# A change to a kernel

A Trainium2 kernel in raw Bass. Each change is traced through the code before it is run; then its result is given, and at the end why.

## The inputs

From the reference program:

~~~python
D_MODEL = 1024
BATCH = 1
SEQ = 1024
DEPTH = 1
DEC_BATCH = 8
DEC_SEQ = 16
PAST_LEN = 512
CHUNK = 64
RMS_EPS = 1e-6
L2_EPS = 1e-6
A_HEADS = 8
A_HEAD_DIM = 64
A_WIDTH = A_HEADS * A_HEAD_DIM
A_PREV_CHUNKS = 8
A_REACH = A_PREV_CHUNKS * CHUNK
A_BAND = A_REACH + CHUNK
MAX_REL = 128
B_HEADS = 4
B_DK = 128
B_DV = 128
B_KW = B_HEADS * B_DK
B_VW = B_HEADS * B_DV
B_CONV_CH = 2 * B_KW + B_VW
CONV_WIDTH = 4
D_FF = 4 * D_MODEL
IN_SPLIT_SIZES = (A_WIDTH, A_WIDTH, A_WIDTH, B_CONV_CH, B_VW, B_HEADS, B_HEADS, D_MODEL, D_MODEL)
IN_COLS = sum(IN_SPLIT_SIZES)
kernel_name = "hybrid_chunkband_attn_gated_deltanet_step"
_drawn_inputs = setup_inputs
def setup_inputs(seed: int = 0) -> dict:
    key = jax.random.key(seed)
    ks = jax.random.split(key, 24)
    f32 = jnp.float32
    cache_len = min(A_REACH, PAST_LEN)
    def nrm(k, shape, scale):
        return jax.random.normal(k, shape, f32) * scale
    def gain(k, shape):
        return 1.0 + 0.02 * jax.random.normal(k, shape, f32)
    return {
        'x_prompt': nrm(ks[0], (BATCH, SEQ, D_MODEL), 1.0),
        'x_sample': nrm(ks[1], (DEC_BATCH, DEC_SEQ, D_MODEL), 1.0),
        'cache_attn_k': nrm(ks[2], (DEPTH, DEC_BATCH, cache_len, A_HEADS, A_HEAD_DIM), 1.0),
        'cache_attn_v': nrm(ks[3], (DEPTH, DEC_BATCH, cache_len, A_HEADS, A_HEAD_DIM), 1.0),
        'state_conv': nrm(ks[4], (DEPTH, DEC_BATCH, CONV_WIDTH - 1, B_CONV_CH), 1.0),
        'state_delta': nrm(ks[5], (DEPTH, DEC_BATCH, B_HEADS, B_DK, B_DV), B_DK ** -0.5),
        'norm_mix_pre': gain(ks[6], (DEPTH, D_MODEL)),
        'w_in': nrm(ks[7], (DEPTH, D_MODEL, IN_COLS), D_MODEL ** -0.5),
        'rel_bias': nrm(ks[8], (DEPTH, A_HEADS, 2 * MAX_REL + 1), 0.2),
        'conv_w': nrm(ks[9], (DEPTH, CONV_WIDTH, B_CONV_CH), CONV_WIDTH ** -0.5),
        'a_log': jnp.log(jax.random.uniform(ks[10], (DEPTH, B_HEADS), f32, 1.0, 16.0)),
        'dt_bias': nrm(ks[11], (DEPTH, B_HEADS), 0.1),
        'delta_norm_w': gain(ks[12], (DEPTH, B_DV)),
        'w_proj_a': nrm(ks[13], (DEPTH, A_WIDTH, D_MODEL), A_WIDTH ** -0.5),
        'w_proj_b': nrm(ks[14], (DEPTH, B_VW, D_MODEL), B_VW ** -0.5),
        'w_out': nrm(ks[15], (DEPTH, D_MODEL, D_MODEL), D_MODEL ** -0.5),
        'norm_mix_post': gain(ks[16], (DEPTH, D_MODEL)),
        'norm_mlp_pre': gain(ks[17], (DEPTH, D_MODEL)),
        'w_up': nrm(ks[18], (DEPTH, D_MODEL, D_FF), D_MODEL ** -0.5),
        'w_down': nrm(ks[19], (DEPTH, D_FF, D_MODEL), D_FF ** -0.5),
        'norm_mlp_post': gain(ks[20], (DEPTH, D_MODEL)),
    }
def setup_inputs(seed=0):
    import zlib
    import numpy as np
    out = dict(_drawn_inputs(seed))
    spreads = {}
    factors = {'dt_bias': 3.915,
     'delta_norm_w': 37.28,
     'norm_mix_post': 10.265,
     'norm_mlp_pre': 37.399,
     'norm_mlp_post': 64.425,
     'rel_bias': 6.114,
     'cache_attn_k': 3.377}
    for name, (base, spread) in spreads.items():
        noise = np.random.default_rng([zlib.crc32(name.encode()), seed]).standard_normal(out[name].shape)
        drawn = base * np.exp(spread * noise) if base else spread * noise
        out[name] = __import__('jax').numpy.asarray(drawn.astype(out[name].dtype))
    for name, factor in factors.items():
        out[name] = (out[name] * factor).astype(out[name].dtype)
    return out
~~~

## The kernel

This version passes the check below. Parts that the changes do not touch are left out, as marked.

~~~python
import math
from contextlib import ExitStack
import concourse.bass as bass
from concourse import mybir
ALU = mybir.AluOpType
ACT = mybir.ActivationFunctionType
AX = mybir.AxisListType
F32 = mybir.dt.float32
F32R = mybir.dt.float32r
P = 128
D = 1024
DC = D // P
TP = 1024
NB, TS = 8, 16
T = TP + NB * TS
NT = T // P
NPT = TP // P
TG, NTG = 384, T // 384
AH, AD = 8, 64
AW = AH * AD
REACH = 512
NR = 128
HB, DK = 4, 128
CW = 4
CONV = 3 * HB * DK
# ... lines 26 to 33 left out
LEVELS = (1, 2, 4, 8, 16, 32)
WRING = 2
# ... lines 36 to 43 left out
def sems(env, tag, *names):
    made = [env.nc.alloc_semaphore(name=f"{tag}_{n}") for n in names]
    env.sems += made
    return made
def clear_sems(env):
    env.nc.clear_and_free_semaphores(env.sems)
    env.nc.all_engine_barrier()
    env.sems = []
def weight_pipe(env, tag, memory):
    w = Env()
    w.raw, w.hi, w.lo = memory
    w.landed = sems(env, tag, *[f"w_landed{i}" for i in range(WRING)])
    w.hi_made, w.lo_made, w.prod = sems(env, tag, "w_hi_made", "w_lo_made", "prod")
    return w
def slab_memory(env, tag, c):
    return [[c.enter_context(env.nc.sbuf_tensor(f"{tag}_{kind}{i}", [P, DC, P], dt)) for i in range(WRING)]
            for kind, dt in (("w_raw", F32), ("w_hi", F32R), ("w_lo", F32R))]
def load_slab(sp, w, i, s, src):
    sp.wait_ge(w.lo_made, 2 * i + s + 1)
    sp.dma_start(w.raw[s][:, :, :], src).then_inc(w.landed[s], 16)
def split_hi(act, w, i, s, last=None):
    act.wait_ge(w.landed[s], 16 * i + 16)
    act.wait_ge(*(last or (w.prod, NTG * (2 * i + s + 1))))
    act.activation(w.hi[s][:, :, :], w.raw[s][:, :, :], ACT.Copy).then_inc(w.hi_made, 1)
# ... lines 68 to 82 left out
def stage_norm_in(env):
    nc, I = env.nc, env.inp
    squared, rooted, inv, scaled, turned, gained, hi_made, lo_made, const, st_turned, st_copied, vec, gain_in = sems(
        env, "n", "squared", "rooted", "inv", "scaled", "turned", "gained", "hi_made", "lo_made",
        "const", "st_turned", "st_copied", "vec", "gain_in")
    xl = sems(env, "n", *[f"x_landed{t}" for t in range(NT)])
    RING = 4
    with ExitStack() as c:
# ... lines 91 to 96 left out
        st = c.enter_context(nc.sbuf_tensor("n_state", [NB * (CW - 1), CONV], F32))
        ps = [c.enter_context(nc.psum_tensor(f"n_ps{i}", [P, 4, P], F32)) for i in range(RING)]
# ... lines 99 to 108 left out
        def split(act, g):
            act.wait_ge(gained, g + 1)
            act.activation(out_of(env.x_hi, g), h[:, g % RING, :, :], ACT.Copy).then_inc(hi_made, 1)
        def gain(dve, g):
            dve.wait_ge(turned, g + 1)
# ... lines 114 to 124 left out
        def _(sp):
# ... lines 126 to 135 left out
            sp.dma_start(st[:, :], I["state_conv"].rearrange("l b w c -> (l b w) c")).then_inc(vec, 16)
# ... lines 137 to 223 left out
        def _(pe):
            pe.wait_ge(const, 3)
            for g in range(2 * NT):
# ... lines 227 to 233 left out
                last.then_inc(turned, 1)
# ... lines 235 to 239 left out
def stage_in_proj(env):
    nc, I = env.nc, env.inp
    with ExitStack() as c:
        w = env.w_in_pipe
        free, out_s0, out_s1, ab_made, conv_in, conv_y, conv_c, silued, ab_hi, ab_lo, tail, halo = sems(
            env, "i", "free", "sent0", "sent1", "ab_made", "conv_in", "conv_y", "conv_c", "silued",
            "ab_hi", "ab_lo", "tail", "halo")
        ab_rows, ab_read, gated, gact = sems(env, "i", "ab_rows", "ab_rows_read", "gates_dve", "gates_act")
# ... lines 248 to 252 left out
        at = env.arena
# ... lines 254 to 258 left out
        st = [staged(f"i_out{i}", [P, T]) for i in range(2)]
# ... lines 260 to 262 left out
        ps = [c.enter_context(nc.psum_tensor(f"i_ps{i}", [P, 512], F32)) for i in range(6)]
        ab_row = staged("i_ab_row", [2 * HB, T])
        at_, sp_m, sp_e = (staged(f"i_{name}", [P, 2 * NT, 2]) for name in ("at", "sp_m", "sp_e"))
        pab = c.enter_context(nc.psum_tensor("i_pab", [P, 2 * NT, 2 * HB], F32))
# ... lines 267 to 273 left out
        def _(sp):
# ... lines 275 to 279 left out
            for dst, row, sem in ((env.v, 2 * AW, env.v_in), (env.q, 0, env.qk_in), (env.k, AW, env.qk_in)):
# ... lines 281 to 295 left out
        def store(act, i, s):
            act.dma_start(env.proj[bass.ds((2 * i + s) * P, P), :], st[s][:, :]).then_inc(sent[s], 16)
        @block.scalar
        def _(act):
            act.wait_ge(ab_land, 16)
            act.activation(wab_hi[:, :, :], wab[:, :, :], ACT.Copy).then_inc(ab_hi, 1)
# ... lines 302 to 319 left out
            with act.Fori(NA // 2, NZ // 2) as i:
                for s in range(2):
# ... lines 322 to 325 left out
                    act.activation(st[s][:, :], y[s][:, :], ACT.Silu).then_inc(silued, 1)
# ... lines 327 to 337 left out
        def _(dve):
# ... lines 339 to 345 left out
            for g in range(NTG):
                dve.tensor_copy(ab_row[:, g * TG:(g + 1) * TG], ps[g][0:2 * HB, 0:TG]).then_inc(ab_read, 1)
            dve.wait_ge(ab_made, 1)
            for x in range(2):
                part = slice(64 * x, 64 * x + 64)
                src = pab[part, :, :].rearrange("i n (k q x) -> i x n k q", k=2, x=2)
                dve.tensor_copy(env.ab[part, :, :, :], src[:, x, :, :, :]).then_inc(tail, 1)
# ... lines 353 to 367 left out
            def plain(a, b):
                with dve.Fori(a, b) as i:
                    for s in range(2):
                        dve.wait_ge(sent[s], 16 * i + 16)
                        for g in range(NTG):
                            m = 3 * (2 * i + s) + g
                            dve.wait_ge(prod, m + 1 + CREDIT)
                            dve.tensor_copy(st[s][:, g * TG:(g + 1) * TG],
                                            ps[3 * s + g][:, 0:TG]).then_inc(free, 1)
            plain(0, NA // 2)
            dve.wait_ge(halo, 2)
            with dve.Fori(NA // 2, NZ // 2) as i:
                for s in range(2):
# ... lines 381 to 386 left out
                    for g in range(NTG):
                        m = 3 * (2 * i + s) + g
                        dve.wait_ge(prod, m + 1 + CREDIT)
                        if g < NTG - 1:
                            dve.tensor_copy(rp[s][:, hist + g * TG:hist + (g + 1) * TG],
                                            ps[3 * s + g][:, 0:TG]).then_inc(free, 1)
                        else:
                            rest = TP - g * TG
                            dve.tensor_copy(rp[s][:, hist + g * TG:hist + TP],
                                            ps[3 * s + g][:, 0:rest]).then_inc(conv_in, 1)
# ... lines 397 to 401 left out
                    dve.tensor_copy(env.conv_tail[:, bass.ds(cc, 1), 0:hist],
                                    rp[s][:, TP:TP + hist].unsqueeze(1)).then_inc(tail, 1)
                    dve.tensor_copy(env.conv_tail[:, bass.ds(cc, 1), hist:].rearrange("p a (b w) -> p (a b) w", w=hist),
                                    rs[s][:, :, TS:TS + hist]).then_inc(tail, 1)
# ... lines 406 to 426 left out
        def _(pe):
            pe.sem_inc(prod, CREDIT)
            pe.wait_ge(ab_lo, 1)
            for g in range(NTG):
                k = 0
                for cc in range(DC):
                    for a, b in ((wab_hi, env.x_lo), (wab_lo, env.x_hi), (wab_hi, env.x_hi)):
                        last = pe.matmul(ps[g][0:2 * HB, 0:TG], a[:, cc, :], b[:, cc, g * TG:(g + 1) * TG],
# ... lines 435 to 438 left out
            for n in range(2 * NT):
                first = TP + 64 * n if n < 2 else 64 * (n - 2)
                for x in range(2):
                    last = pe.matmul(pab[64 * x:64 * x + 64, n, :], ab_row[:, first:first + 64],
                                     env.ident[0:2 * HB, 0:2 * HB], start=True, stop=True)
            last.then_inc(ab_made, 1)
            with pe.Fori(0, HALF) as i:
                for s in range(2):
                    pe.wait_ge(w.lo_made, 2 * i + s + 1 + WRING)
                    for g in range(NTG):
                        m = 3 * (2 * i + s) + g
                        pe.wait_ge(free, m + 1)
                        last = slab_products(pe, w, s, env.x_hi, env.x_lo, ps[3 * s + g][:, 0:TG],
                                             range(DC), slice(g * TG, (g + 1) * TG))
                        last.then_inc(prod, 1)
def stage_attention(env):
    nc, I, O_ = env.nc, env.inp, env.out
    SC = AD ** -0.5
    KEYS = 5 * P
    STEP = AH + 1
    NU = NPT * STEP
    SR = 5
    HIST = CW - 1
    ROWS = (NB + 1) * HIST
    k_l0, v_l0, k_l1, v_l1 = sems(env, "a", "k_cache_landed0", "v_cache_landed0", "k_cache_landed1",
                                  "v_cache_landed1")
    k_landed, v_landed = (k_l0, k_l1), (v_l0, v_l1)
    rb_in, ext_out, hank_in, sb_in, picked = sems(env, "a", "rb_in", "ext_out", "hank_in", "sb_in", "picked")
    far_made, = sems(env, "a", "far_made")
    ext_made, pre_made, pre_a, pre_d, bias_made, saved = sems(
# ... lines 469 to 476 stand in the diff
        q, k, v = env.q, env.k, env.v
        vt = sb("v_tok", [P, NT, AW])
        k_out = nc.alloc_sbuf_tensor_at("a_k_out", [P, NT - NPT // 2, AW], F32, offset=env.ob_at)
        tail_out = nc.alloc_sbuf_tensor_at("a_tail_out", [ROWS, CONV], F32,
                                           offset=env.ob_at + 4 * (NT - NPT // 2) * AW)
        bias = sb("bias", [P, AH, KEYS])
        FAR = KEYS - 2 * P
        bias_s = sb("bias_s", [P, REACH + TS])
        bias_own = sb("bias_own", [P, 2 * P - TS])
        rb = sb("rb", [AH, 2 * NR + 1])
        spare = env.ob_at + 4 * (NT - NPT // 2) * AW + 4 * CONV
        ext = nc.alloc_sbuf_tensor_at("a_ext", [AH, 3 * P], F32, offset=spare)
        so = nc.alloc_sbuf_tensor_at("a_stream_out", [P, P], F32, offset=spare + 12 * P)
        assert spare + 16 * P <= env.tail_at
        kc = [sb(f"k_cache{i}", [P, 4, AW]) for i in range(2)]
        vc = [sb(f"v_cache{i}", [P, 4, AW]) for i in range(2)]
        kt = [sb(f"k_cache_t{i}", [P, 4, REACH]) for i in range(2)]
        hank = kt[0][:, :, :].rearrange("p a b -> p (a b)").rearrange("p (h m) -> p h m", m=2 * P)
        qd = [sb(f"q_diag{i}", [P, 4, 2 * TS]) for i in range(2)]
        late = env.c_at + 4 * CC * 256
        s = [sb(f"s{i}", [P, KEYS]) if i < 3 else nc.alloc_sbuf_tensor_at(
            f"a_s{i}", [P, KEYS], F32, offset=late + 4 * KEYS * (i - 3)) for i in range(SR)]
# ... lines 499 to 508 stand in the diff
        PRE = ([("v", t) for t in range(NT)] + [("k", t) for t in range(NPT // 2, NT)]
               + [("tail", t) for t in range(CC // 4)] + [("bias", t) for t in range(AH // 2)])
        NPRE = len(PRE)
        banks = [S[0][:, 0:512], S[0][:, 512:1024], S[1][:, 0:512], S[1][:, 512:1024]]
        def prompt(u):
            return u % STEP < AH
        def stream(b):
            return b * STEP + AH
        def keys_of(u):
# ... lines 518 to 536 stand in the diff
            sp.wait_ge(ext_made, 2)
            sp.dma_start(scratch, ext[:, :]).then_inc(ext_out, 16)
            sp.wait_ge(ext_out, 16)
# ... lines 540 to 551 stand in the diff
                load_k(b)
                load_v(b)
            sp.wait_ge(pre_d, (NPRE) // 2)
            sp.wait_ge(pre_a, (NPRE + 1) // 2)
            for a, ts in ((0, TP), (P, 0)):
                sp.dma_start(env.c0[:, :, a:a + P], env.proj[3 * AW:3 * AW + CONV, ts:ts + P].rearrange(
                    "(c p) t -> p c t", p=P)).then_inc(env.c_in, 16)
            for h in range(AH):
                sp.dma_start(bias_s[h * TS:(h + 1) * TS, FAR:], bias[0:TS, h, FAR:FAR + P + TS]).then_inc(sb_in, 16)
            half = NPT // 2
            for name, src in (("k", k_out[:, 0:half, :]), ("v", vt[:, half:NPT, :])):
                sp.dma_start(O_[f"prompt_{name}"].rearrange("l a (t p) h d -> p (l a t) (h d)", p=P),
                             src).then_inc(saved, 16)
            for name, src in (("k", k_out[:, half, :]), ("v", vt[:, NPT, :])):
                sp.dma_start(O_[f"sample_{name}"].rearrange("l b t h d -> (l b t) (h d)"),
                             src).then_inc(saved, 16)
            sp.dma_start(O_["prompt_conv"].rearrange("l a w c -> (l a w) c"),
                         tail_out[0:HIST, :]).then_inc(saved, 16)
            sp.dma_start(O_["sample_conv"].rearrange("l b w c -> (l b w) c"),
                         tail_out[HIST:ROWS, :]).then_inc(saved, 16)
            for b in range(2, NB):
                load_k(b)
                load_v(b)
            sp.wait_ge(saved, 16 * 6)
            sp.wait_ge(env.c_in, 32)
        @block.gpsimd
        def _(pool):
# ... lines 579 to 584 left out
            for x in range(2):
                part = slice(64 * x, 64 * x + 64)
                step(pool.tensor_copy(env.cumc[part, :, :], env.cum[part, :, part]))
                step(pool.tensor_copy(env.levc[part, :, :], env.level[part, :, part]))
                step(pool.tensor_copy(env.identc[part, :], env.ident[part, part]))
                step(pool.tensor_copy(env.sel[:, x, :].rearrange("p (k q) -> p k q", q=2),
                                      env.ident[:, :].rearrange("p (q x r) -> p x r q", q=2, x=2)[:, x, 0:2, :]))
# ... lines 592 to 598 left out
            pool.wait_ge(sb_in, 16 * AH)
            pool.tensor_copy(bias_s[:, 0:FAR], bc(bias_s[:, FAR], 1, FAR)).then_inc(far_made, 1)
        def pre_read(eng, n, copy, sem):
            kind, t = PRE[n]
            eng.wait_ge(pre_made, n + 1)
            bank = banks[n % 4]
            if kind == "v":
                dst, src = vt[:, t, :], bank
            elif kind == "k":
                dst, src = k_out[:, t - NPT // 2, :], bank
            elif kind == "tail":
                dst, src = tail_out[:, t * 512:(t + 1) * 512], bank[0:ROWS, :]
            else:
                dst, src = bias[:, 2 * t:2 * t + 2, FAR:], bank.rearrange("p (h m) -> p h m", h=2)
            copy(dst, src).then_inc(sem, 1)
        @block.scalar
# ... lines 615 to 643 stand in the diff
                    if st >= SR:
                        act.wait_ge(r_made, st - SR + 1)
                    x = s[st % SR][:, 0:n]
                    act.activation(x, x, ACT.Exp, scale=-1.0, bias=nmax[:, st % SR:st % SR + 1],
                                   accum_out=rsum[:, st % SR:st % SR + 1]).then_inc(p_made, 1)
        @block.vector
        def _(dve):
            dve.wait_ge(rb_in, 16)
            dve.tensor_scalar(ext[:, 0:2 * P], rb[:, 1:2 * NR + 1], 1.0 / SC, None, ALU.mult).then_inc(ext_made, 1)
            dve.tensor_scalar(ext[:, 2 * P:3 * P], rb[:, 2 * NR:2 * NR + 1].to_broadcast([AH, P]), 1.0 / SC, None, ALU.mult
                              ).then_inc(ext_made, 1)
            for i in range(2):
                dve.memset(qd[i][:, :, :], 0.0).then_inc(qd_made, 1)
            dve.memset(bias_own[:, :], NEG).then_inc(bias_made, 1)
            for n in range(1, NPRE, 2):
                pre_read(dve, n, dve.tensor_copy, pre_d)
            dve.wait_ge(pre_a, (NPRE + 1) // 2)
            dve.wait_ge(pre_d, NPRE // 2)
            dve.memset(bias[0:64, :, KEYS - 64:], NEG).then_inc(bias_made, 1)
            dve.wait_ge(bias_made, 2)
            n_qd = 2
            def soft(u):
                r = u % SR
# ... lines 667 to 673 stand in the diff
                    b, h, n, _ = keys_of(u)
                    W = n * P
                    if n > 2:
                        dve.wait_ge(far_made, 1)
                    dve.tensor_tensor_reduce(x[:, 0:W], ps[:, 0:W], bias[:, h, KEYS - W:], -SC, -NEG, ALU.add, ALU.min,
                                             least).then_inc(s_read, 1)
                else:
                    b = u // STEP
                    if b == 0:
                        dve.wait_ge(sb_in, 16 * AH)
                        dve.tensor_copy(bias_own[:, P - TS:P], bias_s[:, REACH:]).then_inc(bias_made, 1)
                        dve.wait_ge(far_made, 2)
                    dve.tensor_tensor_reduce(x[:, 0:REACH], ps[:, 0:REACH], bias_s[:, 0:REACH], -SC, -NEG, ALU.add, ALU.min,
                                             part[:, 0:1]).then_inc(s_part, 1)
                    dve.wait_ge(s_part, b + 1)
                    if b == 0:
                        dve.wait_ge(bias_made, 3)
                    dve.tensor_tensor_reduce(x[:, REACH:KEYS], ps[:, REACH:KEYS], bias_own[:, P - TS - TS * b:2 * P - TS - TS * b], -SC, part[:, 0:1],
                                             ALU.add, ALU.min, least).then_inc(s_read, 1)
            def recip(u):
                r = u % SR
                dve.wait_ge(p_made, u + 1)
                if u >= SR:
                    dve.wait_ge(p_scaled, u - SR + 1)
                dve.reciprocal(rinv[:, r:r + 1], rsum[:, r:r + 1]).then_inc(r_made, 1)
                dve.wait_ge(r_made, u + 1)
# ... lines 700 to 718 stand in the diff
                        dve.wait_ge(qd_made, 2)
                    if b >= 2:
                        dve.wait_ge(s_made, stream(b - 2) + 1)
                    for half in range(2):
                        dve.tensor_copy(qd[b % 2][64 * half:64 * half + 64, :, TS * half:TS * half + TS],
                                        q[64 * half:64 * half + 64, :, TP + TS * b:TP + TS * (b + 1)]
                                        ).then_inc(qd_made, 1)
                    n_qd += 2
# ... lines 727 to 734 stand in the diff
                if n >= 4:
                    pe.wait_ge(pre_a if n % 2 == 0 else pre_d, (n - 4) // 2 + 1)
                bank = banks[n % 4]
                if kind == "bias" and t == 0:
                    pe.wait_ge(hank_in, 16)
                for i in range(4):
                    o = bank[:, i * P:(i + 1) * P]
                    if kind == "v":
                        last = pe.transpose(o, v[:, i, t * P:(t + 1) * P], env.ident[:, :])
                    elif kind == "k":
                        last = pe.transpose(o, k[:, i, t * P:(t + 1) * P], env.ident[:, :])
                    elif kind == "tail":
                        last = pe.transpose(bank[0:ROWS, i * P:(i + 1) * P], env.conv_tail[:, 4 * t + i, :],
                                            env.ident[:, :])
                    else:
                        h, half = 2 * t + i // 2, i % 2
                        last = pe.matmul(o, hank[:, h, (1 - half) * P:(2 - half) * P], env.flip[:, :],
                                         start=True, stop=True)
                last.then_inc(pre_made, 1)
            pe.wait_ge(pre_a, (NPRE + 1) // 2)
            pe.wait_ge(pre_d, NPRE // 2)
            def scores_pair(u):
                if u:
                    pe.wait_ge(s_read, u)
                b, h, n, k0 = keys_of(u)
                for a in range(0, n * P, 512):
                    z = min(n * P, a + 512)
                    for i in range(2):
                        half = slice(AD * i, AD * i + AD)
                        last = pe.matmul(S[(u + i) % 2][:, a:z], q[half, h // 2, b * P:(b + 1) * P],
                                         k[half, h // 2, k0 + a:k0 + z], start=True, stop=True)
                        if z == n * P:
                            last.then_inc(s_made, 1)
# ... lines 768 to 774 stand in the diff
                              start=True, stop=True)
                for j in range(4):
# ... lines 777 to 825 stand in the diff
                if st < NU:
                    if not prompt(st):
# ... lines 828 to 840 stand in the diff
    NC = NT * 2
    SAMPLE = 2
    GROUPS = [range(a, min(a + 4, NC)) for a in range(0, NC, 4)]
    NG = len(GROUPS)
    def first_token(n):
        return TP + L * n if n < SAMPLE else L * (n - SAMPLE)
    def levels(n):
        return 4 if n < SAMPLE else len(LEVELS)
    def steps(n):
        return (["pair", "turn", "x0", "x0t"] + [f"{j}{x}" for j in range(1, levels(n)) for x in "ab"]
                + (["solve"] if n % 2 else []))
    STEPS = ["pair", "turn", "x0", "x0t"] + [f"{j}{x}" for j in range(1, len(LEVELS)) for x in "ab"] + ["solve"]
    def scan_places(g):
        out = {}
        ns = [n for n in GROUPS[g] if n >= SAMPLE]
        at = 0 if len(ns) == 4 or g + 1 == NG else 2
        for i, n in enumerate(ns):
            out.setdefault(STEPS[at + 2 * i], []).append(("scan", n, "read"))
            out.setdefault(STEPS[at + 2 * i + 1], []).append(("scan", n, "write"))
            out.setdefault(STEPS[at + 2 * i + 2], []).append(("scan", n, "out"))
        return out
    def finals(g):
        return [("fin", g, x) for x in ["mean", "norm"] + [f"turn{i}" for i in range(len(GROUPS[g]) // 2)]]
    def between(g):
        out = {s: [] for s in STEPS}
# ... lines 866 to 872 left out
        if g == 1:
            out["pair"] += [("heads", 2, "write"), ("heads", 3, "spread")]
# ... lines 875 to 892 left out
        last = GROUPS[-1]
# ... lines 894 to 898 left out
        kind, n, s = item
# ... lines 900 to 913 left out
        for kind in ("grp", "prep", "scan", "heads", "fin"):
# ... lines 915 to 918 left out
    for eng, what in (("pe", "products"), ("act", "moved"), ("dve", "combined"), ("pool", "masked")):
        for kind in ("grp", "prep", "scan", "heads", "fin"):
            sem[eng, kind], = sems(env, "d", f"{kind}_{what}")
# ... lines 922 to 932 left out
    c_in = sems(env, "d", "c_landed0", "c_landed1")
    z_in, sq_made, sq_read, gates, gsum, gexp, cleared, dstep, osq, own, sent, mem4_made = sems(
        env, "d", "z_landed", "sq_made", "sq_read", "gates", "gate_sums", "gate_exps", "cleared", "dstep", "o_squared",
        "state_sent", "states_sent", "member4")
    st_l, = sems(env, "d", "states_landed")
    ahead0, ahead1, ahead_hi = sems(env, "d", "slab0_landed", "slab1_landed", "slab0_hi")
    with ExitStack() as c:
        def sb(name, shape):
            return c.enter_context(nc.sbuf_tensor("d_" + name, shape, F32))
        def at(name, shape, offset):
            return nc.alloc_sbuf_tensor_at("d_" + name, shape, F32, offset=offset)
        C = [env.c0, at("c1", [P, CC, 4 * L], env.c_at + 4 * CC * 4 * L)]
# ... lines 945 to 952 left out
        KQ = [sb(f"kq{i}", [P, 2, 2, L]) for i in range(4)]
        M = [sb(f"m{i}", [P, len(LEVELS), 2, L]) for i in range(4)]
        X = [sb(f"x{i}", [P, 2, L]) for i in range(4)]
# ... lines 956 to 961 left out
        WU = [sb(f"wu{i}", [P, 512]) for i in range(8)]
        S, Sd = sb("state", [P, 2, 2, P]), sb("state_decayed", [P, 2, 2, P])
# ... lines 964 to 974 left out
        rows = sb("rows", [P, 4 * L])
# ... lines 976 to 1006 left out
        def _(sp):
# ... lines 1008 to 1039 left out
            dst = O_["prompt_delta"].rearrange("l a (q x) k v -> x k (l a q) v", x=2)
            for x in range(2):
                sp.dma_start(dst[x], S[:, x, :, :]).then_inc(own, 16)
# ... lines 1043 to 1046 left out
        def _(pool):
            for item in SCHED:
# ... lines 1049 to 1051 left out
                if kind == "grp":
# ... lines 1053 to 1063 left out
                    if n == 0:
                        did("pool", ins, item)
                        pool.memset(S[:, :, :, :].rearrange("p x q v -> p (x q v)"), 0.0).then_inc(cleared, 1)
# ... lines 1067 to 1069 left out
                elif s == "pair":
# ... lines 1071 to 1074 left out
                    K = KQ[k][:, :, 1, :]
                    ins = pool.tensor_tensor(M[k][:, 0:2, :, :], bc(K, 1, 2), bc(env.levc[:, 0:2, :], 2, 2), ALU.mult)
                elif s == "x0t":
                    k, nl = slot(n), levels(n)
                    K = KQ[k][:, :, 1, :]
# ... lines 1080 to 1100 left out
                elif s == "mask":
# ... lines 1102 to 1104 left out
                    for x in range(2):
                        src = WU[x][:, 0:256].rearrange("p (a f r t) -> p a f r t", a=4, f=2, r=2)
                        for r in range(2):
                            pool.tensor_copy(Wm[:, x, :, r, :, TS * r:TS * r + TS], src[:, :, :, r, :])
                    for cc in range(2):
                        src = C[0][:, 0:HB, L * cc:L * cc + L].rearrange("p h (f r t) -> p h f r t", f=2, r=2)
# ... lines 1111 to 1121 left out
        def _(act):
# ... lines 1123 to 1129 left out
            for item in SCHED:
# ... lines 1131 to 1133 left out
                if kind == "grp":
                    mine = GROUPS[n]
                    w = L * len(mine)
                    if s == "decay":
                        wait(act, "pe", *item)
                        if n >= 2:
                            wait(act, "dve", "prep", GROUPS[n - 2][-1], "pair")
# ... lines 1141 to 1211 left out
                else:
# ... lines 1213 to 1219 left out
                    if n == 1:
                        act.wait_ge(ahead0, 32)
                        act.activation(env.hi0[:, :, :], env.raw[0][:, :, :], ACT.Copy).then_inc(ahead_hi, 1)
                did("act", ins, item)
        @block.vector
        def _(dve):
# ... lines 1226 to 1239 left out
            dve.tensor_reduce(mem4[:, :], m8, AX.X, ALU.add).then_inc(mem4_made, 1)
            for item in SCHED:
# ... lines 1242 to 1261 left out
                elif kind == "prep":
# ... lines 1263 to 1282 left out
                    elif s == "x0":
                        wait(dve, "dve", "grp", n // 4, "cols")
                        wait(dve, "pool", "prep", n, "turn")
# ... lines 1286 to 1371 left out
        def _(pe):
# ... lines 1373 to 1379 left out
            for item in SCHED:
# ... lines 1381 to 1408 left out
                elif kind == "prep":
# ... lines 1410 to 1422 left out
                    elif s == "turn":
                        wait(pe, "dve", "prep", n, "pair")
# ... lines 1425 to 1429 left out
                    elif s == "x0":
                        wait(pe, "dve", "prep", n, "turn")
                        wait(pe, "pool", "prep", n, "turn")
# ... lines 1433 to 1458 left out
                    else:
                        for m in (n - 1, n):
                            wait(pe, "dve", "prep", m, f"{last_level(m)}b")
                            wait(pe, "dve", "prep", m, "turn")
                            wait(pe, "act", "prep", m, "turn")
# ... lines 1464 to 1472 left out
                elif kind == "scan":
# ... lines 1474 to 1488 left out
                    elif s == "write":
                        wait(pe, "dve", "scan", n, "read")
                        wait(pe, "dve", "prep", n, "turn")
                        for x, p in XP:
                            dst = Z0[:, 256 + p * P:256 + p * P + P] if x else Z2[:, p * P:p * P + P]
# ... lines 1494 to 1541 left out
def stage_tail(env):
    nc, I, O_ = env.nc, env.inp, env.out
# ... lines 1544 to 1564 left out
    land = sems(env, "t", "slab_landed0", "slab_landed1")
    hi_made, lo_made = sems(env, "t", "slab_hi", "slab_lo")
    act_hi, act_lo = sems(env, "t", "act_hi", "act_lo")
    g_in = sems(env, "t", *[f"gates_landed{i}" for i in range(G4)])
    sig, m_prod, m_free, m_scaled, m_sum, mh_made, ml_made = sems(
        env, "t", "sigmoids", "merge_products", "merge_free", "merge_scaled", "merge_sum", "merged_hi", "merged_lo")
    gain_in, gmlp_in, gout_in = sems(env, "t", "gain_landed", "gain_mlp_landed", "gain_out_landed")
    x_in = sems(env, "t", *[f"x_landed{i}" for i in range(XS)])
    r_out = sems(env, "t", *[f"resid_sent{i}" for i in range(XS)])
    o_prod, y0_made, sq0, base, sq1, root1, inv1, y_made, r_made, sq2, root2, inv2, h_made, turned, h_hi, h_lo = sems(
        env, "t", "o_products", "y0_made", "y0_squared", "y0_mean", "y1_squared", "root1", "inv1", "y_made",
        "resid_made", "resid_squared", "root2", "inv2", "h_made", "h_turned", "h_hi", "h_lo")
    up_made, up_read, f_sq, f_hi_made, f_lo_made, down_made, added = sems(
# ... lines 1578 to 1581 left out
    with ExitStack() as c:
        where = env.tail_at
        def at(name, shape, dt=F32, offset=None):
# ... lines 1585 to 1589 left out
        both = env.both
# ... lines 1591 to 1647 left out
        def group(g):
            return slice(g * TG, (g + 1) * TG)
# ... lines 1650 to 1652 left out
        def _(sp):
# ... lines 1654 to 1656 left out
            def load(n):
# ... lines 1658 to 1660 left out
                dst, sem = raw[n % 2], land[n % 2]
# ... lines 1662 to 1733 left out
        def _(pool):
            def split(n):
                key = SLABS[n]
                h, lo = made_in(key)
# ... lines 1738 to 2014 left out
        def _(pe):
            for i, (m, g) in enumerate(MSTEP):
# ... lines 2017 to 2020 left out
                h, lo = made_in(("m", m))
# ... lines 2022 to 2031 left out
            def turn(t):
                pe.wait_ge(h_made, t + 1)
                if t >= 2:
                    pe.wait_ge(h_lo, 2 * (t - 2) + 2)
                for k in range(DC):
                    last = pe.transpose(B[1 + 2 * (t % 2) + k // 4][:, (k % 4) * P:(k % 4 + 1) * P],
                                        tmp[t % TS3][:, k * P:(k + 1) * P], env.ident[:, :])
                last.then_inc(turned, 1)
            for o in range(2 * NT):
# ... lines 2041 to 2054 left out
                for cc in range(DC):
                    h, lo = (flat(x) for x in made_in(("w", 4 * half + cc // 2)))
# ... lines 2057 to 2083 left out
            def row_pair(i, d, first, last):
# ... lines 2085 to 2087 left out
                for a in range(2):
                    h, lo = (flat(x) for x in made_in(("d", i, a)))
# ... lines 2090 to 2133 left out
def build(nc, inp, out):
    with ExitStack() as ctx:
        env = Env()
        env.nc, env.inp, env.out, env.sems = nc, inp, out, []
        def sb(name, shape, dt=F32, c=ctx):
            return c.enter_context(nc.sbuf_tensor(name, shape, dt))
        env.ident = sb("ident", [P, P])
        env.eps = sb("eps", [P, 1])
        env.gains = sb("gains", [P, 1, DC])
        env.proj = nc.dram_tensor("proj", [sum(NSLAB) * P, T], F32).ap()
        env.resid = nc.dram_tensor("resid", [NT, P, D], F32).ap()
        env.arena = (nc.sbuf_base + 31) // 32 * 32
        env.both = sb("oa_ob", [P, DC, T])
        env.oa, env.ob = env.both[:, 0:4, :], env.both[:, 4:8, :]
        env.ob_at = env.arena + DC * T // 2 * 4
        env.tail_at = env.arena + DC * T * 4
        top = nc.sbuf_usable_end // 32 * 32 - 4 * SLAB
        env.raw = [nc.alloc_sbuf_tensor_at(f"t_raw{i}", [P, DC, P], F32, offset=top + i * SLAB) for i in range(2)]
        env.hi0, env.lo0 = (nc.alloc_sbuf_tensor_at(f"t_{kind}0", [P, DC, P], F32R, offset=top + (2 + i) * SLAB)
                            for i, kind in enumerate(("hi", "lo")))
        env.top = top
        with ExitStack() as mix:
# ... lines 2156 to 2172 left out
            with ExitStack() as qkv:
                with ExitStack() as xc:
# ... lines 2175 to 2179 left out
                    env.q, env.k, env.v = (
                        qkv.enter_context(nc.sbuf_tensor(n, [P, 4, T], F32, side="right")) for n in ("q", "k", "v"))
# ... lines 2182 to 2210 left out
~~~

## The check

Each version is built for the chip and then run in the instruction-level simulator with its race detector on. The run must end, and the outputs must be finite and agree with the reference within bounds. A version can fail by a data race, a semaphore race, a deadlock, NaN or inf, wrong values, a read of memory that it has not written, or a refusal by the build. The simulator fills memory that was never written with NaN and refuses most reads of bytes that still belong to an earlier tile. The race detector takes semaphore waits and drains, with what follows from them, as order. Queue order serves between TensorE's matmuls and transposes, except in the row-tile case below; on another engine it does not order a compute instruction's write after an earlier compute instruction's read, whatever the distance. It also counts as data races, when nothing orders them, two engines on one PSUM bank and 32-partition quadrant, reads included; two matmuls from different row tiles of one tiling mode into one bank and quadrant; and two Pool instructions in which different Q7 cores both read or both write the same 16 partitions, the cores being counted from each operand's start partition. A wait on an engine's compute instruction covers its earlier compute instructions. Most reads of SBUF or PSUM bytes last written under another tensor's name are refused, padding included.

## Change 1, to the kernel above

~~~diff
--- before.py
+++ after.py
@@ -469,8 +469,8 @@
         env, "a", "ext_made", "pre_made", "pre_read_act", "pre_read_dve", "bias_made", "saved")
     s_made, s_read, s_part, p_made, p_scaled = sems(
         env, "a", "s_made", "s_read", "s_part", "p_made", "p_scaled")
-    tr_made, tr_read, av_made, av_read, r_made, qd_made = sems(
-        env, "a", "tr_made", "tr_read", "av_made", "av_read", "r_made", "qd_made")
+    tr_made, tr_read, av_made, av_read, r_made, qd_made, tk_made, tk_read = sems(
+        env, "a", "tr_made", "tr_read", "av_made", "av_read", "r_made", "qd_made", "tk_made", "tk_read")
     with ExitStack() as c:
         def sb(name, shape):
             return c.enter_context(nc.sbuf_tensor("a_" + name, shape, F32))
@@ -499,10 +499,11 @@
         assert late + 8 * KEYS <= env.c_at + 16 * T
         nmax, rsum, rinv = sb("nmax", [P, SR]), sb("rsum", [P, SR]), sb("rinv", [P, SR])
         part = sb("part", [P, 1])
-        pt = [sb(f"p_t{i}", [P, KEYS]) for i in range(2)]
+        pt = [sb(f"p_t{i}", [P, KEYS]) if i < 2 else nc.alloc_sbuf_tensor_at(
+            f"a_p_t{i}", [P, KEYS], F32, offset=env.ob_at + 4 * KEYS * (i - 2)) for i in range(4)]
         S = [c.enter_context(nc.psum_tensor(f"a_S{i}", [P, 1024], F32)) for i in range(2)]
         TR = c.enter_context(nc.psum_tensor("a_TR", [P, 1024], F32))
-        O = [c.enter_context(nc.psum_tensor(f"a_O{i}", [P, 512], F32)) for i in range(2)]
+        TK, O = (c.enter_context(nc.psum_tensor(f"a_{name}", [P, 512], F32)) for name in ("TK", "O"))
         scratch = nc.dram_tensor("bias_ext", [AH, 3 * P], F32).ap()
         overlap = bass.AP(scratch.tensor, 0, [[1, P], [3 * P, AH], [1, 2 * P]])
         block = c.enter_context(nc.Block())
@@ -518,19 +519,18 @@
             b, h = divmod(u, STEP)
             n = min(b + 1, 5)
             return b, h, n, (b - n + 1) * P
-        def jobs(st):
+        def group(u):
+            return 5 * (u // STEP) + u % STEP // 2
+        def side_jobs(st):
+            b, h = divmod(st, STEP)
             out = []
-            if 0 <= st - 3 < NU:
-                out.append(("P", st - 3))
-            b, h = divmod(st, STEP)
-            if b and h == AH - 3:
-                out.append(("X", stream(b - 1)))
-            if b < NB and h in (AH - 4, AH - 2):
-                out.append(("K", 2 * b + (h == AH - 2)))
+            if b and h == AH - 2:
+                out.append(("X", b - 1))
+            if b < NB and AH - 5 <= h < AH - 1:
+                out.append(("K", 4 * b + h - AH + 5))
             return out
-        STEPS = NU + 6
-        order = [j for st in range(STEPS) for j in jobs(st)]
-        job = {j: n for n, j in enumerate(order)}
+        STEPS = NU + 7
+        side = {j: n for n, j in enumerate(j for st in range(STEPS) for j in side_jobs(st))}
         @block.sync
         def _(sp):
             sp.dma_start(rb[:, :], I["rel_bias"].rearrange("l h r -> (l h) r")).then_inc(rb_in, 16)
@@ -540,12 +540,12 @@
             sp.dma_start(hank, overlap).then_inc(hank_in, 16)
             def load_k(b):
                 if b >= 2:
-                    sp.wait_ge(tr_made, job["K", 2 * (b - 2) + 1] + 1)
+                    sp.wait_ge(tk_made, side["K", 4 * (b - 2) + 3] + 1)
                 sp.dma_start(kc[b % 2][:, :, :], I["cache_attn_k"][0, b].rearrange("(t p) h d -> p t (h d)", p=P)
                              ).then_inc(k_landed[b % 2], 16)
             def load_v(b):
                 if b >= 2:
-                    sp.wait_ge(av_made, stream(b - 2) + 1)
+                    sp.wait_ge(av_made, group(stream(b - 2)) + 1)
                 sp.dma_start(vc[b % 2][:, :, :], I["cache_attn_v"][0, b].rearrange("(t p) h d -> p t (h d)", p=P)
                              ).then_inc(v_landed[b % 2], 16)
             for b in range(2):
@@ -615,29 +615,32 @@
         def _(act):
             for n in range(0, NPRE, 2):
                 pre_read(act, n, lambda d, x: act.activation(d, x, ACT.Copy), pre_a)
-            def tr_out(j):
+            def turned(u):
+                n = keys_of(u)[2] * P if prompt(u) else KEYS
+                act.wait_ge(tr_made, u + 1)
+                if u == 2:
+                    act.wait_ge(saved, 16 * 6)
+                if u >= 4:
+                    act.wait_ge(av_made, group(u - 4) + 1)
+                act.activation(pt[u % 4][:, 0:n], TR[:, 0:n], ACT.Copy).then_inc(tr_read, 1)
+            def side_out(j):
                 kind, x = j
-                act.wait_ge(tr_made, job[j] + 1)
-                if kind == "P":
-                    n = keys_of(x)[2] * P if prompt(x) else KEYS
-                    if x >= 2:
-                        act.wait_ge(av_made, x - 1)
-                    dst, src = pt[x % 2][:, 0:n], TR[:, 0:n]
-                elif kind == "X":
-                    b = x // STEP
-                    turned = TR[:, 0:P].rearrange("p (j w q) -> p j w q", w=2, q=TS)
-                    act.activation(env.oa[0:64, :, TP + TS * b:TP + TS * (b + 1)], turned[0:64, :, 0, :], ACT.Copy)
-                    dst, src = env.oa[64:P, :, TP + TS * b:TP + TS * (b + 1)], turned[64:P, :, 1, :]
+                act.wait_ge(tk_made, side[j] + 1)
+                if kind == "X":
+                    stood = TK[:, 0:P].rearrange("p (j w q) -> p j w q", w=2, q=TS)
+                    act.activation(env.oa[0:64, :, TP + TS * x:TP + TS * (x + 1)], stood[0:64, :, 0, :], ACT.Copy)
+                    act.activation(env.oa[64:P, :, TP + TS * x:TP + TS * (x + 1)], stood[64:P, :, 1, :], ACT.Copy
+                                   ).then_inc(tk_read, 1)
                 else:
-                    b, half = divmod(x, 2)
+                    b, pair = divmod(x, 4)
                     if b >= 2:
                         act.wait_ge(s_made, stream(b - 2) + 1)
-                    dst = kt[b % 2][:, 2 * half:2 * half + 2, :].rearrange("p a b -> p (a b)")
-                    src = TR[:, :]
-                act.activation(dst, src, ACT.Copy).then_inc(tr_read, 1)
+                    act.activation(kt[b % 2][:, pair, :], TK[:, :], ACT.Copy).then_inc(tk_read, 1)
             for st in range(STEPS):
-                for j in jobs(st):
-                    tr_out(j)
+                if 0 <= st - 3 < NU:
+                    turned(st - 3)
+                for j in side_jobs(st):
+                    side_out(j)
                 if st < NU:
                     n = keys_of(st)[2] * P if prompt(st) else KEYS
                     act.wait_ge(s_read, st + 1)
@@ -667,7 +670,7 @@
                 x, ps = s[r], S[u % 2]
                 dve.wait_ge(s_made, u + 1)
                 if u >= SR:
-                    dve.wait_ge(tr_made, job["P", u - SR] + 1)
+                    dve.wait_ge(tr_made, u - SR + 1)
                     dve.wait_ge(p_made, u - SR + 1)
                 least = nmax[:, r:r + 1]
                 if prompt(u):
@@ -700,19 +703,19 @@
                 x = s[r][:, 0:keys_of(u)[2] * P if prompt(u) else KEYS]
                 dve.tensor_scalar(x, x, rinv[:, r:r + 1], None, ALU.mult).then_inc(p_scaled, 1)
             def out(u):
+                dve.wait_ge(av_made, group(u) + 1)
                 if prompt(u):
                     b, h = divmod(u, STEP)
-                    half = slice(AD * (h % 2), AD * (h % 2) + AD)
-                    dve.wait_ge(av_made, u + 1)
-                    dve.tensor_copy(env.oa[half, h // 2, b * P:(b + 1) * P], O[u % 2][half, 0:P]).then_inc(av_read, 1)
+                    dve.tensor_copy(env.oa[:, h // 2, b * P:(b + 1) * P], O[:, 0:P]).then_inc(av_read, 1)
                 else:
-                    dve.wait_ge(av_made, u + 1)
                     if u >= STEP:
-                        dve.wait_ge(tr_made, job["X", u - STEP] + 1)
-                    dve.tensor_copy(so[:, :], O[u % 2][:, 0:P]).then_inc(av_read, 1)
+                        dve.wait_ge(tk_made, side["X", u // STEP - 1] + 1)
+                    dve.tensor_copy(so[:, :], O[:, 0:P]).then_inc(av_read, 1)
             for st in range(STEPS):
-                if st < NU:
+                if st < NU and (st % STEP % 2 == 0 or not prompt(st)):
                     soft(st)
+                    if prompt(st):
+                        soft(st + 1)
                 if st + 1 < NU and not prompt(st + 1):
                     b = (st + 1) // STEP
                     if n_qd == 2:
@@ -727,8 +730,9 @@
                 u = st - 1
                 if 0 <= u < NU:
                     recip(u)
-                if 0 <= st - 5 < NU:
-                    out(st - 5)
+                u = st - 6
+                if 0 <= u < NU and (u % STEP % 2 or not prompt(u)):
+                    out(u)
         @block.tensor
         def _(pe):
             for n, (kind, t) in enumerate(PRE):
@@ -768,7 +772,7 @@
             def scores_stream(u):
                 pe.wait_ge(s_read, u - 1)
                 ps, b = S[u % 2], u // STEP
-                pe.wait_ge(tr_read, job["K", 2 * b + 1] + 1)
+                pe.wait_ge(tk_read, side["K", 4 * b + 3] + 1)
                 pe.wait_ge(qd_made, 2 + 2 * (b + 1))
                 for j in range(4):
                     pe.matmul(ps[2 * TS * j:2 * TS * (j + 1), 0:REACH], qd[b % 2][:, j, :], kt[b % 2][:, j, :],
@@ -777,49 +781,48 @@
                     last = pe.matmul(ps[2 * TS * j:2 * TS * (j + 1), REACH:KEYS], qd[b % 2][:, j, :], k[:, j, TP:T],
                                      start=True, stop=True)
                 last.then_inc(s_made, 1)
-            def turn(j):
+            def turn(u):
+                if u:
+                    pe.wait_ge(tr_read, u)
+                pe.wait_ge(p_scaled, u + 1)
+                for i in range(keys_of(u)[2] if prompt(u) else 5):
+                    last = pe.transpose(TR[:, i * P:(i + 1) * P], s[u % SR][:, i * P:(i + 1) * P], env.ident[:, :])
+                last.then_inc(tr_made, 1)
+            def side_turn(j):
                 kind, x = j
-                if job[j]:
-                    pe.wait_ge(tr_read, job[j])
-                if kind == "P":
-                    pe.wait_ge(p_scaled, x + 1)
-                    n = keys_of(x)[2] if prompt(x) else 5
-                    for i in range(n):
-                        last = pe.transpose(TR[:, i * P:(i + 1) * P], s[x % SR][:, i * P:(i + 1) * P],
+                if side[j]:
+                    pe.wait_ge(tk_read, side[j])
+                if kind == "X":
+                    pe.wait_ge(av_read, group(stream(x)) + 1)
+                    last = pe.transpose(TK[:, 0:P], so[:, :], env.ident[:, :])
+                else:
+                    b, pair = divmod(x, 4)
+                    pe.wait_ge(k_landed[b % 2], 16 * (b // 2 + 1))
+                    for t in range(4):
+                        last = pe.transpose(TK[:, t * P:(t + 1) * P], kc[b % 2][:, t, pair * P:(pair + 1) * P],
                                             env.ident[:, :])
-                elif kind == "X":
-                    pe.wait_ge(av_read, x + 1)
-                    last = pe.transpose(TR[:, 0:P], so[:, :], env.ident[:, :])
-                else:
-                    b, half = divmod(x, 2)
-                    pe.wait_ge(k_landed[b % 2], 16 * (b // 2 + 1))
-                    for i in range(8):
-                        pair, t = 2 * half + i // 4, i % 4
-                        last = pe.transpose(TR[:, i * P:(i + 1) * P], kc[b % 2][:, t, pair * P:(pair + 1) * P],
-                                            env.ident[:, :])
-                last.then_inc(tr_made, 1)
+                last.then_inc(tk_made, 1)
             def values_pair(u):
-                pe.wait_ge(tr_read, job["P", u + 1] + 1)
+                pe.wait_ge(tr_read, u + 2)
                 if u:
-                    pe.wait_ge(av_read, u)
+                    pe.wait_ge(av_read, group(u))
                 b, h, n, k0 = keys_of(u)
                 for i in range(n):
                     for w in range(2):
-                        last = pe.matmul(O[(u + w) % 2][AD * w:AD * w + AD, 0:P],
+                        last = pe.matmul(O[AD * w:AD * w + AD, 0:P],
                                          vt[:, k0 // P + i, (h + w) * AD:(h + w + 1) * AD],
-                                         pt[(u + w) % 2][:, i * P:(i + 1) * P], start=i == 0, stop=i == n - 1)
-                        if i == n - 1:
-                            last.then_inc(av_made, 1)
+                                         pt[(u + w) % 4][:, i * P:(i + 1) * P], start=i == 0, stop=i == n - 1)
+                last.then_inc(av_made, 1)
             def values_stream(u):
-                pe.wait_ge(tr_read, job["P", u] + 1)
-                pe.wait_ge(av_read, u - 1)
+                pe.wait_ge(tr_read, u + 1)
+                pe.wait_ge(av_read, group(u))
                 b = u // STEP
                 pe.wait_ge(v_landed[b % 2], 16 * (b // 2 + 1))
                 for i in range(5):
                     for j in range(4):
                         vals = vc[b % 2][:, i, j * P:(j + 1) * P] if i < 4 else vt[:, NPT, j * P:(j + 1) * P]
                         rows = slice(2 * TS * j, 2 * TS * (j + 1))
-                        last = pe.matmul(O[u % 2][rows, 0:P], pt[u % 2][:, i * P + 2 * TS * j:i * P + 2 * TS * (j + 1)],
+                        last = pe.matmul(O[rows, 0:P], pt[u % 4][:, i * P + 2 * TS * j:i * P + 2 * TS * (j + 1)],
                                          vals, start=i == 0, stop=i == 4)
                 last.then_inc(av_made, 1)
             for st in range(STEPS):
@@ -828,13 +831,16 @@
                         scores_stream(st)
                     elif st % STEP % 2 == 0:
                         scores_pair(st)
-                u = st - 4
-                if 0 <= u < NU and prompt(u) and u % STEP % 2:
-                    values_pair(u - 1)
-                for j in jobs(st):
-                    turn(j)
-                if 0 <= u < NU and not prompt(u):
-                    values_stream(u)
+                u = st - 5
+                if 0 <= u < NU:
+                    if not prompt(u):
+                        values_stream(u)
+                    elif u % STEP % 2:
+                        values_pair(u - 1)
+                if 0 <= st - 3 < NU:
+                    turn(st - 3)
+                for j in side_jobs(st):
+                    side_turn(j)
 def stage_delta(env):
     nc, I, O_ = env.nc, env.inp, env.out
     L = 64
~~~

### Trace

1. The diff, in order.
- Semaphores `tk_made` and `tk_read` are added.
- `pt` grows from 2 to 4 slots; slots 2 and 3 lie at `env.ob_at`.
- PSUM tensors `O[0]`, `O[1]` become `TK` and one `O`.
- `jobs`/`job` become `group`, `side_jobs`, `side`, with `STEPS = NU + 7`.
- SP loads wait on `tk_made` and `av_made` by new counts.
- ACT: `turned` and `side_out`.
- DVE: new `soft` wait, paired `soft`, new `out`, delayed to `st - 6`.
- PE: `turn`, `side_turn`, `values_pair`, `values_stream`, and a new step order.

2. PSUM space. S takes 2 × 4 KiB, TR 4 KiB, TK 2 KiB and O 2 KiB. That is 16 KiB, exactly the 8 banks, and TK and O have a bank each. The preliminary `banks` are all inside S, so TR, TK and O are idle then.

3. SBUF overlay. KEYS = 640, so a slot is 2560 bytes and slots 2 and 3 cover 5120 bytes from `env.ob_at`. `k_out` covers 5·512·4 = 10240 bytes from there, while `ext` and `so` start beyond it at `spare`. Can ACT overwrite `k_out` while it is being sent? The first overlay write is `turned(2)`, behind `act.wait_ge(saved, 16 * 6)`. Exactly six DMAs increment `saved`: two prompt k/v, two sample k/v, two conv. The full total 96 admits no partial mixture, and the Trainium skill's DMA page says the full count means that data has landed. The `k_out` writers come before those DMAs through `pre_a` and `pre_d`. Slot 3 is first written by `turned(3)`, later on ACT.

4. Does that wait close a cycle? SP reaches the six sends after `pre_d`, `pre_a`, two ungated load pairs and DMAs that are issued without later waits. The gated loads for b ≥ 2 stand after the sends. Nothing in the sends depends on ACT's step 5.

5. Stale bytes in `pt`. `turned(u)` writes 0:n under the slot's own name, and `values_pair` reads i < n blocks of the same unit. For b = 0 that is 128 columns written and 128 read. Stream units write 640 and read 5 blocks. No byte is read through `k_out`'s name afterwards.

6. Slot reuse. `turned(u)` waits `av_made` at `group(u - 4) + 1`. `group` gives 0,0,1,1,2,2,3,3,4 for u = 0..8 and 5 for u = 9. `av_made` now rises once per pair and once per stream, five per block, which agrees. Example: u = 12 reuses slot 0 of u = 8, waits 5, and `values_stream(8)` is the fifth increment. Example: u = 4 waits 1, the pair (0,1).

7. TR. `turn(u)` waits `tr_read` ≥ u and increments `tr_made` once; `turned(u)` waits u + 1 and increments `tr_read` once. Side jobs no longer use these counters, so `values_pair(u)`'s wait for u + 2 means both transposed copies are done, and `values_stream`'s u + 1 likewise.

8. TK order. Block 0 yields K0..K3 at steps 3..6, numbers 0..3. Block 1 yields K4, K5, K6 at 12..14, then X0 (7) and K7 (8) at step 15. Step 78 is b = 8, h = 6 and yields X7; 78 is the last index of 79. `side_turn` waits `tk_read` ≥ its number; `side_out` waits `tk_made` ≥ number + 1. In X the first ACT copy has no increment, but the second one's increment covers it by the stated rule on earlier instructions.

9. K contents. `side_turn` puts kc[:, t, pair] into TK columns tP, and ACT copies 512 columns to kt[:, pair, :]. All four pairs are filled, and `scores_stream` waits `tk_read` for 4b + 3. For b = 2, overwriting kt[0] waits `s_made` of `stream(0) + 1`. Writing K0 over `hank` is safe, since the `tk_made` wait follows the hank matmuls on PE. `load_k(b)` waits for the last K of b - 2, which covers all reads of kc.

10. O. `values_pair` writes head h in rows 0–63 and h + 1 in 64–127, both from 128-partition operands, hence one row tile. Do the interleaved starts clear each other? The PSUM page of the Trainium skill limits the clear to the bank and the quadrants written: {0,1} and {2,3} here. The starts are therefore independent. Streams use one quadrant per j, again separate.

11. Reading O. `out` copies all 128 rows to `env.oa[:, h // 2, ...]` for odd h, placing even and odd heads as before. PE waits `av_read` ≥ `group(u)`, the number of all previous groups, before writing. Thus DVE and PE never share the bank unordered.

12. `so`. `out(17)` waits for X0 before rewriting it; X0 at PE step 15 waits `av_read` ≥ 5, met by `out(8)` at DVE step 14. `out(71)` is at step 77 and X7 at 78. All 128 rows of `so` are written by then.

13. Paired `soft` and deadlock, early. At DVE step 4, `soft(5)` waits `tr_made` ≥ 1 and `p_made` ≥ 1. `turn(0)` is at PE step 3 and needs only `recip(0)`, DVE step 1. Step 2's `soft(3)` needs `s_made` 4 from `scores_pair(2)`, already issued.

14. Middle, across a stream. DVE step 7 does the qd copies, so PE step 8 can run `scores_stream(8)` with `s_read` ≥ 7 and K3 read. `soft(8)` waits `tr_made` 4, from PE step 6. At DVE step 9, `soft(10)` waits `tr_made` 6, from PE step 8.

15. The tightest place is PE step 13. `values_stream(8)` waits `av_read` ≥ 4, which is `out(7)` at DVE step 13. Ahead of that stand `soft(13)`, `soft(14)` and `recip(12)`. The scores for 13 and 14 are issued at PE 13 before the values; `soft(14)` needs `turn(9)`, PE 12; `recip(12)` needs ACT's `exp` of step 12, behind `turned(9)` and K4, both produced at PE 12. `out(7)` needs `values_pair(6)`, PE 12. No dependency points to anything after the waiting instruction.

16. Next, `values_pair(9)` at PE 15 needs `out(8)` at DVE 14, behind `recip(13)` and ACT step 13's `turned(10)`, from PE 13's `turn(10)`. That closes. At the end `turn(71)` is PE 74, `values_stream(71)` PE 76, `out(71)` DVE 77.

17. Score slots and scalars. `soft(u)` takes slot u % 5 after `tr_made` u - 4 and `p_made` u - 4, so the transpose and the exp of u - 5 are finished; the transpose itself followed `p_scaled`, ordering DVE's own earlier read. `rsum` keeps its `r_made` wait, and `rinv` its `p_scaled` wait. S reuse is held by `s_read` u for pairs and u - 1 for streams.

18. V loads. `load_v(b)` waits `group(stream(b - 2)) + 1`: 5 for b = 2, the completion of `values_stream(8)`. It needs nothing from a later load. The printed attention code has no remaining `job[...]` use; the omitted Pool lines are not guessed at.

19. Weighing. The riskiest new access is ACT's write of `pt[2]` over `k_out`, closed by `act.wait_ge(saved, 16 * 6)`. The next is the single O bank, closed by `pe.wait_ge(av_read, group(u))` with the step order traced at PE 13. No fault is found on the printed lines, so the forecast is a pass.

Verdict before the run: it passes the check (chance of passing: 91 in 100).

### Result

The version passed the check. It also gave the right result on a Trainium2 chip.

## Why change 1 passed

A near version failed with a data race:

~~~text
PsumBankConflict: PSUM bank conflict (core 0): Activation READ(a_rest) and the earlier PE WRITE(a_rest) both use PSUM bank 7, partitions 0-31, and nothing orders them: the earlier instruction is PE instruction #3473 and engine Activation is only synchronized with PE instructions through #3472.
Prior Instruction I-3135 :  PE Matmult wait:S[a_tr_read]>=2 out=[dt.float32@a_rest_set+1152:[[1536, 64], [1, 128]]] in=[dt.float32@a_p_t0_set:[[640, 128], [1, 128]], dt.float32@a_v_tok_set:[[4608, 128], [1, 64]]] start_tensor_calc=True stop_tensor_calc=True tile_size=(128, 64) tile_position=(0, 0) 
[cut]
~~~

From that version to this one (the hunks that bear on the fault; 10 others are left out):

~~~diff
--- before.py
+++ after.py
@@ -502,8 +502,7 @@
         pt = [sb(f"p_t{i}", [P, KEYS]) if i < 2 else nc.alloc_sbuf_tensor_at(
             f"a_p_t{i}", [P, KEYS], F32, offset=env.ob_at + 4 * KEYS * (i - 2)) for i in range(4)]
-        S = c.enter_context(nc.psum_tensor("a_S", [P, 4 * KEYS], F32))
-        rest = c.enter_context(nc.psum_tensor("a_rest", [P, 3 * 512], F32))
-        TR, TK = rest[:, 0:KEYS], rest[:, KEYS:KEYS + 512]
-        O = [rest[:, KEYS + 512 + i * P:KEYS + 512 + (i + 1) * P] for i in range(2)]
+        S = [c.enter_context(nc.psum_tensor(f"a_S{i}", [P, 1024], F32)) for i in range(2)]
+        TR = c.enter_context(nc.psum_tensor("a_TR", [P, 1024], F32))
+        TK, O = (c.enter_context(nc.psum_tensor(f"a_{name}", [P, 512], F32)) for name in ("TK", "O"))
         scratch = nc.dram_tensor("bias_ext", [AH, 3 * P], F32).ap()
         overlap = bass.AP(scratch.tensor, 0, [[1, P], [3 * P, AH], [1, 2 * P]])
@@ -813,10 +805,10 @@
             def values_pair(u):
                 pe.wait_ge(tr_read, u + 2)
-                if group(u) >= 2:
-                    pe.wait_ge(av_read, group(u) - 1)
+                if u:
+                    pe.wait_ge(av_read, group(u))
                 b, h, n, k0 = keys_of(u)
                 for i in range(n):
                     for w in range(2):
-                        last = pe.matmul(O[group(u) % 2][AD * w:AD * w + AD, :],
+                        last = pe.matmul(O[AD * w:AD * w + AD, 0:P],
                                          vt[:, k0 // P + i, (h + w) * AD:(h + w + 1) * AD],
                                          pt[(u + w) % 4][:, i * P:(i + 1) * P], start=i == 0, stop=i == n - 1)
~~~

The place most easily broken is the pair `TK` and `O`. ACT reads `TK` in `side_out` while PE writes `O` in `values_pair`, and no semaphore orders every side read against those matmuls. The line creating `TK, O` as two separate `[P, 512]` PSUM tensors keeps them apart: each fills one 2 KiB bank.

The near version packed them into `rest`. There `TK` was columns 640 to 1151 and `O[0]` began at 1152. Bank 7 holds columns 1024 to 1535 of `rest`, because S filled banks 0 to 4, so the last 128 columns of `TK` shared it with both `O` views.

The message names the write at `a_rest_set+1152` with `S[a_tr_read]>=2`, which is `values_pair(0)`. The ACT instruction is not printed. It must be a K copy of block 0, since of ACT's reads only the K copies reach `TK`'s last 128 columns, and later ones wait for PE work after `values_pair(0)`. The message does not say which: ACT's waits reach PE #3472, while the first values matmul is #3473, and the near version's step order is not printed.

The message and the PSUM page state the same rule: two engines on one bank and quadrant need an order, even at disjoint columns. Within the single `O` bank, `pe.wait_ge(av_read, group(u))` puts each new write after the earlier DVE reads.

The slots over `k_out` are held by `act.wait_ge(saved, 16 * 6)`, and six sends supply exactly 96.

The trace in hindsight. The forecast was right. Step 2 decided it, by giving `TK` and `O` a bank each; step 11 added the order inside `O`. Recounted: `group(8)` is 4; K0 to K3 fall at steps 3 to 6; X0 is number 7 and K7 number 8; `turn(71)`, `values_stream(71)` and `out(71)` fall at 74, 76 and 77. The pass settles the doubts about deadlock in steps 13 to 16 and about the `k_out` overlay in step 3. Step 18 left the omitted Pool lines open. The trace ranked the overlay as riskiest, but the near run shows that bank separation between `TK` and `O` mattered as much.

To carry over. When PSUM tensors are split or packed anew, compute the 2 KiB banks that each view spans, and for any bank shared by two engines look for a semaphore that orders them, even where their columns are disjoint.
